# A change to a kernel

A Trainium2 kernel in raw Bass. Each change is traced through the code before it is run; then its result is given, and at the end why.

## The inputs

From the reference program:

~~~python
D_MODEL = 1024
BATCH = 1
SEQ = 256
DEPTH = 1
EPS = 1e-6
GRID_W = 64
D_MIX = D_MODEL
GLA_HEADS = 4
GLA_DK = 64
GLA_DV = 128
GLA_KEY_WIDTH = GLA_HEADS * GLA_DK
GLA_WIDTH = GLA_HEADS * GLA_DV
GLA_GATE_RANK = 16
GLA_GATE_NORM = 16.0
GLA_CHUNK = 64
ATT_HEADS = 8
ATT_KV_HEADS = 2
ATT_HEAD_DIM = 64
ATT_WIDTH = ATT_HEADS * ATT_HEAD_DIM
ATT_KV_WIDTH = ATT_KV_HEADS * ATT_HEAD_DIM
Q_BLOCK = 128
ROPE_THETA = 10000.0
N_GROUPS = 8
EXPERTS_PER_GROUP = 8
N_EXPERTS = N_GROUPS * EXPERTS_PER_GROUP
TOP_K = 2
D_EXPERT = 512
MOE_BLOCK = 128
IN_SIZES = (GLA_KEY_WIDTH, GLA_KEY_WIDTH, GLA_WIDTH, GLA_WIDTH,
            GLA_GATE_RANK, GLA_GATE_RANK,
            ATT_WIDTH, ATT_KV_WIDTH, ATT_KV_WIDTH)
D_IN = 2336
N_MEM = 256
NORM_EPS = 1e-6
NEG_INF = -1e30
MIX_WIDTH = D_MODEL
MOBA_WIDTH = MIX_WIDTH // 2
RET_WIDTH = MIX_WIDTH - MOBA_WIDTH
MOBA_HEAD_DIM = 64
MOBA_HEADS = MOBA_WIDTH // MOBA_HEAD_DIM
MOBA_BLOCK = 256
MOBA_TOPK = 3
MOBA_Q_BLOCK = 32
def setup_inputs(seed=0):
    out = dict(first_inputs(seed))
    for name, value in second_inputs(seed + 1).items():
        if name != "x":
            out[name + "_2"] = value
    return out
def setup_inputs(seed=0):
    import zlib
    import numpy as np
    out = dict(_drawn_inputs(seed))
    spreads = {}
    factors = {'gla_up_fwd_bias': 2.936,
     'gla_out_gain': 3.78,
     'q_norm_gain': 2.859,
     'k_norm_gain': 2.768,
     'b_group': 4.863,
     'b_expert': 5.897,
     'att_out_gain': 4.025,
     'norm2_gain': 2.816}
    for name, (base, spread) in spreads.items():
        noise = np.random.default_rng([zlib.crc32(name.encode()), seed]).standard_normal(out[name].shape)
        drawn = base * np.exp(spread * noise) if base else spread * noise
        out[name] = __import__('jax').numpy.asarray(drawn.astype(out[name].dtype))
    for name, factor in factors.items():
        out[name] = (out[name] * factor).astype(out[name].dtype)
    return out
~~~

## The kernel

This version passes the check below. Parts that the changes do not touch are left out, as marked.

~~~python
from contextlib import ExitStack
import numpy as np
import concourse.bass as bass
from concourse import mybir
F32 = mybir.dt.float32
I32 = mybir.dt.int32
ALU = mybir.AluOpType
ACT = mybir.ActivationFunctionType
AX = mybir.AxisListType
P = 128
SEQ, D = 256, 1024
TT = SEQ // P
KD = D // P
EPS = 1e-6
GLA_H, GLA_DK, GLA_DV, GLA_CHUNK, GLA_RANK = 4, 64, 128, 64, 16
GATE_NORM = 16.0
GQA_H, GQA_KV, HD = 8, 2, 64
NG, EPG, NE, F_EXP = 8, 8, 64, 512
D_IN = 2336
# ... lines 20 to 32 left out
NB = NE // BATCH
MAX_ROUNDS = SEQ // TOK
NEG = -1e30
# ... lines 36 to 40 left out
MOE_UNITS = [(part, q) for q in range(BATCH) for part in ("gate", "up", "down")]
assert len(MOE_UNITS) == 2 * RING
def shape_constants():
# ... lines 44 to 52 left out
    cols = {
        "ident": np.eye(P, dtype=f),
        "neghalf": np.full((P, 32), -0.5),
        "cum_f": np.concatenate([fwd.astype(f) - ref_f, fwd], 1),
        "cum_b": np.concatenate([bwd.astype(f) - ref_b, bwd], 1),
        "rest_f": same & (s > t),
        "rest_b": same & (s < t),
# ... lines 60 to 66 stand in the diff
    pos = np.arange(SEQ)
    inv = (f(10000.0) ** (-np.arange(0, 32, 2, dtype=f) / f(32))).astype(f)
    ang = np.concatenate([(pos // 64).astype(f)[:, None] * inv, (pos % 64).astype(f)[:, None] * inv], -1).astype(f)
    cos, sin = np.cos(ang).astype(f), np.sin(ang).astype(f)
    by_tile = lambda a: a.reshape(TT, P, -1).transpose(1, 0, 2).reshape(P, -1)
    cols["gqa_cos"] = by_tile(np.repeat(cos, 2, axis=1))
    cols["gqa_sin"] = by_tile(sin)
    cols["gqa_nsin"] = by_tile(-sin)
    at, n = {}, 0
    for name, a in cols.items():
        at[name] = (n, n + a.shape[1])
        n += a.shape[1]
    c1 = np.concatenate([np.asarray(a, f) for a in cols.values()], 1)
# ... lines 80 to 99 left out
    mask = np.concatenate([fwd, fwd, bwd, bwd], 1).astype(np.int32)
    return c1, at, c2, at2, mask
def build(nc, t_in, consts, out):
    c1_at, c2_at = consts["c1_at"], consts["c2_at"]
    with ExitStack() as ctx:
# ... lines 105 to 128 left out
        def S(name):
            name = counted.get(name, (name,))[0]
            if name not in sems:
                sems[name] = ctx.enter_context(nc.semaphore(name))
            return sems[name]
        def at(name, value):
            _, base, stride = counted.get(name, (name, 0, 1))
            return S(name), base + stride * value
# ... lines 137 to 139 left out
        xT_ = sb("xT", KD * SEQ)
        xT = xT_.rearrange("p (k s) -> p k s", k=KD)
        mix_ = sb("mix", TT * D)
        mix = mix_.rearrange("p (t d) -> p t d", t=TT)
        big = sb("big", 6144)
        aux = sb("aux", 7680)
        c1 = sb("c1", consts["c1"].shape[1])
        c2 = sb("c2", KD * SEQ)
        gla_mask = sb("gla_mask", 4 * P, I32)
        row_gain = sb("row_gain", 2 * D).rearrange("p (r d) -> p r d", r=2)
        col_gain = sb("col_gain", 6 * KD).rearrange("p (r k) -> p r k", r=6)
# ... lines 151 to 153 left out
        def C1(name, lo=0, hi=None):
            a, b = c1_at[name]
            return c1[:, a + lo:(b if hi is None else a + hi)]
        def C2(name, lo=0, hi=None):
            a, b = c2_at[name]
            return c2[:, a + lo:(b if hi is None else a + hi)]
        ident = C1("ident")
        bank = [ctx.enter_context(nc.psum_tensor(f"bank{i}", [P, 512], F32)) for i in range(8)]
# ... lines 162 to 171 left out
        gain_rows = aux[0:6 * KD, 4096:4096 + P]
# ... lines 173 to 181 left out
        small = big[:, TT * D_IN:6144]
# ... lines 183 to 185 left out
        gla_gain = sb("gla_gain", GLA_DV)[:, :]
        qk_gain = small[:, 768:896]
        att_gain = small[:, 896:1408]
# ... lines 189 to 199 left out
        def cut(n):
            cut_at[0] += n
            return big[:, cut_at[0] - n:cut_at[0]]
# ... lines 203 to 209 stand in the diff
        gate_of = cut(2 * NE).rearrange("p (t e) -> p t e", t=TT)
        place = cut(2 * NE).rearrange("p (t e) -> p t e", t=TT)
        slots_now = cut(TOK)
        rounds_f = cut(8)
        sel = cut(2 * P).rearrange("p (t s) -> p t s", t=TT)
        sel_gate = cut(2 * P).rearrange("p (t s) -> p t s", t=TT)
        sel_gateT = cut(2 * P)
        xg = cut(KD * P).rearrange("p (k s) -> p k s", k=KD)
        eg = cut(2 * P).rearrange("p (i c) -> p i c", i=2)
        hx = cut(2 * P).rearrange("p (i j f) -> p i j f", i=2, j=4)
# ... lines 220 to 281 left out
        def _(sp):
            for t in range(TT):
                sp.dma_start(x[:, t, :], x_rows[:, t, :]).then_inc(S(f"x_in{t}"), 16)
            for g, (c, n) in enumerate(IN_UNITS):
                src = chunks(t_in["w_in"][0])[:, :, c:c + n]
                dst = slot(g)[:, 0:KD * n].rearrange("p (k c) -> p k c", k=KD)
                if g == 0:
                    sp.dma_start(dst[:, 0:4, :], src[:, 0:4, :]).then_inc(S("w1_first"), 16)
                    sp.dma_start(dst[:, 4:8, :], src[:, 4:8, :]).then_inc(S("w1_in0"), 16)
                else:
                    sp.dma_start(dst, src).then_inc(S(f"w1_in{g}"), 16)
# ... lines 293 to 297 left out
            def moe_load(u, expert):
                part, _ = MOE_UNITS[u]
# ... lines 300 to 332 left out
            for u, (src, view, signal, value) in enumerate(post):
                if u < RING:
                    part, q = MOE_UNITS[u + RING]
                    sp.wait_ge(S("moe_d" if part == "down" else "moe_gu"), rounds * NE + (q + 2 - BATCH))
                else:
                    sp.wait_ge(*at(post[u - RING][2], post[u - RING][3]))
                dst = view(slot(G2 + u))
                if isinstance(src, tuple):
                    for w in range(2):
                        sp.dma_start(dst[:, :, w, :], src[w]).then_inc(S(f"w2_in{u % RING}"), 16)
                else:
                    h = src.shape[1] // 2
                    sp.dma_start(dst[:, 0:h, :], src[:, 0:h, :]).then_inc(S(f"w2_in{u % RING}"), 16)
                    sp.dma_start(dst[:, h:, :], src[:, h:, :]).then_inc(S(f"w2_in{u % RING}"), 16)
# ... lines 347 to 351 left out
        def _(pool):
            def load(dst, src, name):
                pool.dma_start(dst, src).then_inc(S(name), 16)
# ... lines 355 to 358 left out
            W = GLA_H * GLA_DK
            load(gate_up[0:16, 0:W], t_in["gla_up_fwd"][0], "gateup_in")
# ... lines 361 to 371 stand in the diff
            def rstd(name, n, width, col, ready):
                pool.wait_ge(*at(f"{name}_ss", ready))
                pool.tensor_scalar(stat[:, col:col + n], stat[:, col:col + n], 1.0 / width, EPS, ALU.mult,
                                   ALU.add).then_inc(S("pool_chain"), 1)
                pool_chain[0] += 1
                pool.wait_ge(*at("pool_chain", pool_chain[0]))
                pool.tensor_tensor(stat[:, col:col + n], stat[:, col:col + n], C1("neghalf", 0, n),
# ... lines 379 to 381 left out
                rstd_tile("n1", t, 0)
# ... lines 383 to 388 stand in the diff
                pool.wait_ge(*at("mm_rstd", t + 1))
# ... lines 390 to 393 left out
            load(row_gain[:, 1, :], t_in["final_gain"].rearrange("(o d) -> o d", o=1).to_broadcast([P, D]), "finalgain_in")
            rstd_tile("att", 0, 2, 512)
            for t in range(TT):
                rstd("gla", GLA_H, GLA_DV, 8 + GLA_H * t, t + 1)
# ... lines 398 to 427 left out
        def _(pe):
            def transposes(name, src, t, b0=None):
                if b0 is None:
                    pe.wait_ge(*at(f"{name}_n", t + 1))
                    b0 = 4 + 2 * t
                for k in range(KD):
                    i = pe.transpose(bank[b0 + k // 4][:, (k % 4) * P:(k % 4 + 1) * P],
                                     src[:, t, k * P:(k + 1) * P], ident)
                i.then_inc(S(f"{name}_tp"), 1)
            def wait_T(name, t):
                pe.wait_ge(*at(f"{name}_Ta", t + 1))
                pe.wait_ge(*at(f"{name}_Tv", t + 1))
# ... lines 440 to 451 left out
            def linear_T(name, g, rhsT, j0=0, tiles=slice(0, SEQ)):
                w = slot(g).rearrange("p (k c) -> p k c", k=KD)
                lo, hi = tiles.start, tiles.stop
# ... lines 455 to 500 left out
            def in_products():
# ... lines 502 to 515 stand in the diff
                                i.then_inc(S("in_mm"), 1)
                            yield
            def key_products():
# ... lines 519 to 521 left out
                for j in range(4):
# ... lines 523 to 525 left out
                    if j >= 2:
                        pe.wait_ge(*at("ck_ev", j - 1))
# ... lines 528 to 537 left out
            def project(n):
                for _ in range(n):
                    next(in_steps)
            def keys(n):
                for _ in range(n):
                    next(key_steps)
            pe.wait_ge(*at("c1_in", 16))
            for t in range(TT):
# ... lines 546 to 564 stand in the diff
                          stop=True).then_inc(S("gate_mm"), 1)
            project(12)
            def decay_sums(i4):
# ... lines 568 to 570 left out
                for t in range(TT):
                    i = pe.matmul(bank[6 + i4 % 2][:, t * SEQ:(t + 1) * SEQ],
                                  la[:, t, di * SEQ + r * P:di * SEQ + (r + 1) * P],
                                  C1("cum_f" if di == 0 else "cum_b"), start=True, stop=True)
                i.then_inc(S("sum_mm"), 1)
            pe.wait_ge(*at("c1_rest", 16))
# ... lines 577 to 590 left out
            for t in range(TT):
                pe.wait_ge(*at(f"in_ev{t}", 3))
# ... lines 593 to 628 left out
            def gqa_values(n):
                pe.wait_ge(*at("gqa_PT", n + 1))
                if n == 4:
                    pe.wait_ge(*at("att_o", 1))
# ... lines 633 to 651 left out
            def gla_chunk_kv(di):
                pe.wait_ge(*at("key_rest", di + 1))
                if di == 0:
                    pe.wait_ge(*at("gla_masked", GLA_H))
                    for t in range(TT):
                        pe.wait_ge(*at(f"in_ev{t}", 4))
# ... lines 658 to 669 left out
            def gla_out(t):
# ... lines 671 to 673 left out
                for h in range(GLA_H):
                    r, o = h // 2, 64 * (h % 2)
                    b = bank[6 + h % 2]
                    dst = b[:, r * P:(r + 1) * P]
# ... lines 678 to 691 left out
            for n in range(10):
# ... lines 693 to 707 left out
                    gla_chunk_kv(n - 4)
                if n in (6, 7):
# ... lines 710 to 723 stand in the diff
            wait_T("mix", 1)
            product("out", xT, 0, 1, slot(OUT_G[0]).rearrange("p (k c) -> p k c", k=KD))
# ... lines 726 to 728 left out
            keys(4)
# ... lines 730 to 733 left out
            for t in range(TT):
# ... lines 735 to 739 left out
                if t == 0:
                    keys(4)
            keys(12)
            pe.wait_ge(*at("picked", 1))
            pe.matmul(bank[3][:, 0:NE], C1("before"), picked[:, 0, :], start=True, stop=True)
            pe.matmul(bank[3][:, NE:2 * NE], C1("before"), picked[:, 1, :], start=True, stop=False)
            pe.matmul(bank[3][:, NE:2 * NE], C1("ones"), picked[:, 0, :], start=False, stop=True)
# ... lines 747 to 754 stand in the diff
            with pe.Fori(0, rounds) as c, pe.Fori(0, NB) as b:
                it = c * NB + b
                def arrive(part, q):
                    u = MOE_UNITS.index((part, q))
                    pe.wait_ge(*at(f"moe_in{u % RING}", it * 32 + 16 * (u // RING + 1)))
# ... lines 760 to 769 left out
                    i.then_inc(S("moe_gu"), 1)
                def down(q):
# ... lines 772 to 777 stand in the diff
                    for k in range(4):
                        for m in range(4):
                            i = pe.matmul(bank[6 + q % 2][TOK * m:TOK * (m + 1), 0:SEQ],
                                          hT[:, q % 2, TOK * k:TOK * (k + 1)], w[:, k, SEQ * m:SEQ * (m + 1)],
# ... lines 782 to 790 stand in the diff
                        i = pe.matmul(bank[2 + k // 4][:, (k % 4) * P:(k % 4 + 1) * P], xn[:, t, k * P:(k + 1) * P],
# ... lines 792 to 797 stand in the diff
                    hidden_pair(q)
                    down(q)
                pe.wait_ge(*at("moe_selT", it + 1))
                pe.wait_ge(*at("moe_y_a", it * BATCH + BATCH))
                pe.wait_ge(*at("moe_y_v", it * BATCH + BATCH))
                for half in range(2):
                    for t in range(TT):
                        n = 2 * half + t
                        if n >= 2:
                            pe.wait_ge(*at("moe_xadd", it * 4 + n))
# ... lines 808 to 932 left out
        def _(act):
            A = nc.scalar.activation
            act_chain = [0]
            def link(i):
                i.then_inc(S("act_chain"), 1)
                act_chain[0] += 1
                act.wait_ge(*at("act_chain", act_chain[0]))
# ... lines 940 to 946 left out
            def evac_T(name, gain=None, dst=xT, tiles=range(TT), b0=(4, 6)):
                for t in tiles:
                    act.wait_ge(*at(f"{name}_tp", t + 1))
                    src = bank[b0[t]]
                    if gain is None:
                        i = A(dst[:, 0:4, t * P:(t + 1) * P], src[:, :].rearrange("p (k s) -> p k s", k=4), ACT.Copy)
                    else:
                        for k in range(4):
                            i = A(dst[:, k, t * P:(t + 1) * P], src[:, k * P:(k + 1) * P], ACT.Copy,
                                  scale=col_gain[:, gain, k:k + 1])
                    i.then_inc(S(f"{name}_Ta"), 1)
            def softmax(name, units, pr, key_tiles, score_banks, tile0_out=None):
                heads, NSB, NPR = units // TT, len(score_banks), pr.shape[1]
                for n in range(units):
# ... lines 961 to 965 left out
                    w = key_tiles(n // heads) * P
# ... lines 967 to 981 stand in the diff
                act.wait_ge(*at("in_mm", 2 * u + 1))
                A(proj[:, 0, c:c + n], bank[0][:, 0:n], ACT.Copy, scale=stat[:, 0:1]).then_inc(S("in_ev0"), 1)
# ... lines 984 to 989 stand in the diff
                link(A(gate_tmp[:, 0, t, :], bank[6 + t][:, :], ACT.Abs))
            for t in range(TT):
                i = A(gate_tmp[:, 1, t, :], gate_tmp[:, 0, t, :], ACT.Exp, scale=-1.0)
# ... lines 993 to 995 left out
            for t in range(TT):
                A(gqa_tmp[:, t, :, :].rearrange("p h d -> p (h d)"), proj[:, t, C_AQ:C_AV], ACT.Square
                  ).then_inc(S("gqa_sq"), 1)
            for t in range(TT):
                A(gate_tmp[:, 0, t, :], gate_tmp[:, 1, t, :], ACT.Ln, bias=1.0).then_inc(S("gate_ln"), 1)
# ... lines 1001 to 1027 left out
            def gla_copies(t):
                act.wait_ge(*at("gla_o", t + 1))
                for odd in range(2):
                    src = bank[6 + odd][:, 0:2 * P].rearrange("p (r d) -> p r d", r=2)
                    for dst, f, name in ((o_gla[:, t, :], ACT.Copy, "gla_oc"), (gate_tmp[:, 1, t, :], ACT.Square, "gla_sq")):
                        A(dst.rearrange("p (r o d) -> p r o d", r=2, o=2)[:, :, odd, :], src, f).then_inc(S(name), 1)
            def att_squares(t):
                act.wait_ge(*at("att_o", t + 1))
                square("att", o_att, 2, mem_junk[:, :, 0:512], t)
# ... lines 1037 to 1040 left out
            in_evac(4)
            gqa_exp(6)
# ... lines 1043 to 1059 stand in the diff
                square("n2", x, 4, mix, t)
                evac_T("n2", 5, tiles=(t,), b0=(4, 4))
                act.wait_ge(*at("n2_rstd", t + 1))
                A(xn[:, t, :].rearrange("p (k q) -> p q k", k=KD), x[:, t, :].rearrange("p (q k) -> p q k", k=KD), ACT.Copy,
                  scale=stat[:, 4 + t:5 + t]).then_inc(S("n2_n"), 1)
            act.wait_ge(*at("route_d", 1))
            A(rg[1], rg[0], ACT.Exp).then_inc(S("route_e"), 1)
            act.wait_ge(*at("route_d", 2))
            A(rs[6], rs[5], ACT.Exp).then_inc(S("route_e"), 1)
            for j in range(2, 4):
                keys(j)
            act.wait_ge(*at("moegain_in", 16))
            act.wait_ge(*at("rounds_ready", 1))
# ... lines 1073 to 1084 stand in the diff
                    act.wait_ge(*at("moe_d", it * BATCH + q + 1))
                    for m in range(2):
                        i = A(y_batch[TOK * q:TOK * (q + 1), SEQ * m:SEQ * (m + 1)],
                              bank[6 + q % 2][TOK * m:TOK * (m + 1), 0:SEQ], ACT.Copy)
                    i.then_inc(S("moe_y_a"), 1)
            squares("fin", x, 6, mix, lambda t: act.wait_ge(*at("moe_x", 1)))
            def evac_even(name, n, dst_of, bank_of, scale=1.0):
                for u in range(n):
                    act.wait_ge(*at(f"{name}_mm", 2 * u + 1))
                    A(dst_of(u), bank_of(u), ACT.Copy, scale=scale).then_inc(S(f"{name}_ev0"), 1)
            def two_chunks(dst, j):
                return dst[:, 2 * j:2 * j + 2, :].rearrange("p k s -> p (k s)")
            squares("pm", x, 38, mix, lambda t: act.wait_ge(*at("x_final", t + 1)))
# ... lines 1098 to 1101 left out
            A(two_chunks(r_qT, 0), bank[0][:, :], ACT.Copy).then_inc(S("r_T"), 1)
            act.wait_ge(*at("in2_mm", 11))
            A(proj2[:, 0, IN2_UNITS[5]:IN2_UNITS[5] + 512], bank[2][:, :], ACT.Copy).then_inc(S("in2_ev0"), 1)
            for r in range(2):
# ... lines 1106 to 1108 left out
                A(two_chunks(m_qT, r), bank[4 + r][:, :], ACT.Copy, scale=HD ** -0.5).then_inc(S("m_T"), 1)
# ... lines 1110 to 1112 left out
            A(ret_g, proj2[:, :, C_RG:C_RG + 512], ACT.Silu).then_inc(S("rg_silu"), 1)
            act.wait_ge(*at("ret_o", TT))
            for t in range(TT):
                A(r_square[:, t, :], bank[t][:, :], ACT.Square).then_inc(S("ret_sq"), 1)
            for t in range(TT):
                A(ret_o[:, t, :], bank[t][:, :], ACT.Copy).then_inc(S("ret_oc"), 1)
            softmax("moba", 16, m_probs, lambda t: t + 1, (2, 3, 0, 1))
            evac_T("mix2")
            def y_half(name, t):
                for u in range(2):
                    act.wait_ge(*at(f"{name}_mm", 2 * t + u + 1))
                    A(y[:, t, 512 * u:512 * (u + 1)], bank_y(name, u, t)[:, :], ACT.Copy).then_inc(S(f"{name}_ev{t}"), 1)
# ... lines 1125 to 1141 left out
            for j in range(KF):
# ... lines 1143 to 1145 left out
                A(ff_e[:, j % 4, :], bank[j % 4][:, 0:SEQ], ACT.Silu).then_inc(S("ff_silu"), 1)
# ... lines 1147 to 1150 left out
        def _(dve):
            V = nc.vector
            dve_chain = [0]
            def link(i):
                i.then_inc(S("dve_chain"), 1)
                dve_chain[0] += 1
                dve.wait_ge(*at("dve_chain", dve_chain[0]))
# ... lines 1158 to 1166 left out
            def evac_T(name, gain=None, dst=xT, tiles=range(TT), b0=(4, 6)):
                for t in tiles:
                    dve.wait_ge(*at(f"{name}_tp", t + 1))
                    src = bank[b0[t] + 1]
                    if gain is None:
                        i = V.tensor_copy(dst[:, 4:8, t * P:(t + 1) * P], src[:, :].rearrange("p (k s) -> p k s", k=4))
                    else:
                        i = V.tensor_tensor(dst[:, 4:8, t * P:(t + 1) * P], src[:, :].rearrange("p (k s) -> p k s", k=4),
                                            col_gain[:, gain, 4:8].unsqueeze(2).to_broadcast([P, 4, P]), ALU.mult)
                    i.then_inc(S(f"{name}_Tv"), 1)
# ... lines 1177 to 1191 left out
                output(1)
            def plain_max(name, score_banks):
# ... lines 1194 to 1200 stand in the diff
            def in_evac(u):
                c, n = IN_UNITS[u]
                dve.wait_ge(*at("in_mm", 2 * u + 2))
                V.tensor_scalar(proj[:, 1, c:c + n], bank[1][:, 0:n], stat[:, 1:2], None, ALU.mult
                                ).then_inc(S("in_ev1"), 1)
            in_evac(0)
# ... lines 1207 to 1212 stand in the diff
            qk = proj[:, :, C_AQ:C_AV].rearrange("p t (h d) -> p t h d", d=HD)
            dve.wait_ge(*at("gqa_sq", TT))
            V.tensor_reduce(stat[:, 16:16 + TT * NH].rearrange("p (t h) -> p t h", t=TT), gqa_tmp, AX.X, ALU.add
                            ).then_inc(S("gqa_ss"), 1)
            dve.wait_ge(*at("qkgain_in", 32))
            for a, b, g in ((0, GQA_H, 0), (GQA_H, NH, HD)):
                gain = qk_gain[:, g:g + HD].unsqueeze(1).unsqueeze(1).to_broadcast([P, TT, b - a, HD])
# ... lines 1220 to 1225 left out
            dve.wait_ge(*at("c1_rest", 16))
# ... lines 1227 to 1254 left out
            def gla_mask_scores(h):
                dve.wait_ge(*at("gla_sc", h + 1))
                V.copy_predicated(scores[:, h, :], gla_mask[:, :], bank[6 + h % 2][:, :]).then_inc(S("gla_masked"), 1)
# ... lines 1258 to 1272 left out
            def gqa_max(n):
                t, h = n // 4, GQA_PAIRS[n % 4][0]
                dve.wait_ge(*at("gqa_sc", n + 1))
                V.tensor_reduce(negmax[:, 8 * t + h:8 * t + h + 3:2], bank[2 + n % 2][:, :].rearrange("p (j s) -> p j s", j=2),
                                AX.X, ALU.max, negate=True).then_inc(S("gqa_nm"), 1)
# ... lines 1278 to 1282 left out
            def gqa_output(t):
                dve.wait_ge(*at("gqa_pv", 4 * (t + 1)))
                link(V.reciprocal(ersum[:, 8 * t:8 * t + 8], esum[:, 8 * t:8 * t + 8]))
                V.tensor_tensor(o_att[:, t, :].rearrange("p (h d) -> p h d", d=HD),
                                bank[5][:, :].rearrange("p (h d) -> p h d", d=HD),
                                ersum[:, 8 * t:8 * t + 8].unsqueeze(2).to_broadcast([P, 8, HD]), ALU.mult
                                ).then_inc(S("att_o"), 1)
            def gla_squares_sum(t):
                dve.wait_ge(*at("gla_sq", 2 * (t + 1)))
                V.tensor_reduce(stat[:, 8 + 4 * t:12 + 4 * t], gate_tmp[:, 1, t, :].rearrange("p (h d) -> p h d", h=GLA_H),
                                AX.X, ALU.add).then_inc(S("gla_ss"), 1)
# ... lines 1294 to 1298 left out
            def mix_tile(t):
                dve.wait_ge(*at("att_rstd", t + 1))
                V.scalar_tensor_tensor(mix[:, t, 512:1024], o_att[:, t, :], stat[:, 2 + t:3 + t], att_gain, ALU.mult, ALU.mult)
                dve.wait_ge(*at("gg_silu", t + 1))
                V.tensor_tensor(mix[:, t, 0:512], o_gla[:, t, :], gla_sg[:, t, :], ALU.mult).then_inc(S("mix_n"), 1)
# ... lines 1304 to 1318 left out
            dve.wait_ge(*at("mask_in", 16))
# ... lines 1320 to 1332 left out
            gqa_output(0)
# ... lines 1334 to 1338 left out
            dve.wait_ge(*at("glagain_in", 16))
            gla_squares_sum(0)
# ... lines 1341 to 1353 stand in the diff
                V.tensor_tensor(xs, xs, bank[(2 * u + t) % 4][:, :], ALU.add).then_inc(S(f"{name}_ev{t}"), 1)
            add_out("out", 0, 0)
            add_out("out", 0, 1)
            add_out("out", 1, 0)
            evac_T("n2", 5, tiles=(0,), b0=(4, 4))
            add_out("out", 1, 1)
            evac_T("n2", 5, tiles=(1,), b0=(4, 4))
            for t in range(TT):
                dve.wait_ge(*at("route_mm", t + 1))
                dve.wait_ge(*at("n2_rstd", t + 1))
                i = V.scalar_tensor_tensor(logits[:, t, :], bank[t][:, 0:72], stat[:, 4 + t:5 + t], b_route, ALU.mult, ALU.add)
# ... lines 1365 to 1371 stand in the diff
                link(V.tensor_reduce(top, src, AX.X, ALU.max))
                link(V.tensor_tensor(tmp, src, over(top, n), ALU.is_equal))
                link(V.tensor_tensor(tmp, tmp, rank, ALU.mult))
                link(V.tensor_reduce(rs[11], tmp, AX.X, ALU.max))
# ... lines 1376 to 1389 stand in the diff
            link(V.reciprocal(rs[4], rs[3]))
            dve.wait_ge(*at("route_e", 2))
            link(V.tensor_scalar(rs[7], rs[6], 1.0, None, ALU.add))
# ... lines 1393 to 1409 stand in the diff
            V.memset(stat[:, 123:124], 0.0).then_inc(S("moe_d"), 1)
# ... lines 1411 to 1437 stand in the diff
                    for q in range(BATCH):
                        dve.wait_ge(*at("moe_e", it * BATCH + q + 1))
# ... lines 1440 to 1443 left out
                        dve.wait_ge(*at("moe_h", it * BATCH + q + 1))
                        V.transpose(hT[:, q % 2, :], hx[:, q % 2, :, :].rearrange("p j f -> p (j f)")
                                    ).then_inc(S("moe_hT"), 1)
                        dve.wait_ge(*at("moe_d", it * BATCH + q + 1))
# ... lines 1448 to 1451 left out
                    for n in range(4):
                        half, t = n // 2, n % 2
# ... lines 1454 to 1460 stand in the diff
            V.memset(stat[:, 121:122], 0.0).then_inc(S("moe_x"), 1)
# ... lines 1462 to 1485 left out
            for c0, nh, hw, name in ((C_MQ, 2 * MOBA_H, 8, "moba"), (C_RQ, 2 * RET_H, 32, "ret")):
                v = proj2[:, :, c0:c0 + nh * HD].rearrange("p t (h d) -> p t h d", d=HD)
                lo, hi = v[:, :, :, 0:hw], v[:, :, :, hw:2 * hw]
# ... lines 1489 to 1497 left out
                V.tensor_tensor(hi, tmp[2], tmp[3], ALU.add).then_inc(S("rope"), 1)
# ... lines 1499 to 1511 left out
            V.tensor_reduce(stat[:, 40:48], r_square[:, :, :].rearrange("p t (h d) -> p (t h) d", h=RET_H), AX.X,
                            ALU.add).then_inc(S("ret_ss"), 1)
# ... lines 1514 to 1541 left out
            def add_normed(of, col, row, signal, t):
# ... lines 1543 to 1545 left out
                V.tensor_tensor(x[:, t, :], x[:, t, :], y[:, t, :], ALU.add).then_inc(S(signal), 1)
# ... lines 1547 to 1582 left out
def kernel(**inputs):
# ... lines 1584 to 1586 left out
    arrays, t_in = {}, {}
# ... lines 1588 to 1591 left out
        t_in[name] = dram(f"in_{name}_dram", np.ascontiguousarray(inputs[name]))
    c1, c1_at, c2, c2_at, mask = shape_constants()
    consts = {"c1": dram("const_1", c1), "c2": dram("const_2", c2), "mask": dram("const_mask", mask),
# ... lines 1595 to 1599 left out
~~~

## The check

Each version is built for the chip and then run in the instruction-level simulator with its race detector on. The run must end, and the outputs must be finite and agree with the reference within bounds. A version can fail by a data race, a semaphore race, a deadlock, NaN or inf, wrong values, a read of memory that it has not written, or a refusal by the build. The simulator fills memory that was never written with NaN and refuses most reads of bytes that still belong to an earlier tile.

## Change 1, to the kernel above

~~~diff
--- before.py
+++ after.py
@@ -60,7 +60,6 @@
         "before": s < t,
         "ones": np.ones((P, P)),
         "rank8": np.tile(NG - np.arange(NG), (P, 1)),
-        "rank64": np.tile(NE - np.arange(NE), (P, 1)),
         "slot": np.tile(np.arange(TOK), (P, 1)),
         "rounds": np.tile(TOK * np.arange(1, MAX_ROUNDS), (P, 1)),
     }
@@ -203,7 +202,8 @@
         w_route = aux[:, 6144:6144 + KD * 72].rearrange("p (k e) -> p k e", k=KD)
         b_route = aux[:, 6720:6792]
         logits = cut(2 * 72).rearrange("p (t e) -> p t e", t=TT)
-        rt = [cut(128).rearrange("p (t e) -> p t e", t=TT) for _ in range(5)]
+        rt = [cut(128).rearrange("p (t e) -> p t e", t=TT) for _ in range(3)]
+        r8 = [cut(16).rearrange("p (t e) -> p t e", t=TT) for _ in range(6)]
         rg = [cut(16).rearrange("p (t e) -> p t e", t=TT) for _ in range(4)]
         rs = [cut(TT) for _ in range(12)]
         picked = cut(2 * NE).rearrange("p (t e) -> p t e", t=TT)
@@ -361,11 +361,8 @@
             load(gate_up[16:32, W:2 * W], t_in["gla_up_bwd"][0], "gateup_in")
             load(gate_up[32:33, 0:W], t_in["gla_up_fwd_bias"], "gateup_in")
             load(gate_up[32:33, W:2 * W], t_in["gla_up_bwd_bias"], "gateup_in")
-            load(gla_mask[:, :], consts["mask"], "mask_in")
-            load(gla_gain, t_in["gla_out_gain"][0:1, :].to_broadcast([P, GLA_DV]), "glagain_in")
             load(qk_gain[:, 0:HD], t_in["q_norm_gain"][0:1, :].to_broadcast([P, HD]), "qkgain_in")
             load(qk_gain[:, HD:], t_in["k_norm_gain"][0:1, :].to_broadcast([P, HD]), "qkgain_in")
-            load(att_gain, t_in["att_out_gain"][0:1, :].to_broadcast([P, 512]), "attgain_in")
             pool_chain = [0]
             def rstd_tile(name, t, col, width=D):
                 rstd(name, 1, width, col + t, t + 1)
@@ -383,6 +380,9 @@
             pool.wait_ge(*at("w1_in0", 16))
             for t in range(TT):
                 load(mem[:, t, :], mem_rows[:, t, :], f"mem_in{t}")
+            load(gla_mask[:, :], consts["mask"], "mask_in")
+            load(gla_gain, t_in["gla_out_gain"][0:1, :].to_broadcast([P, GLA_DV]), "glagain_in")
+            load(att_gain, t_in["att_out_gain"][0:1, :].to_broadcast([P, 512]), "attgain_in")
             load(moe_gain, t_in["norm2_gain"][0].rearrange("(p k) -> p k", p=P), "moegain_in")
             for t in range(TT):
                 rstd_tile("mm", t, 36)
@@ -502,14 +502,14 @@
                 for u, (c, n) in enumerate(IN_UNITS):
                     w = slot(u)[:, 0:KD * n].rearrange("p (k c) -> p k c", k=KD)
                     pe.wait_ge(*at("w1_first" if u == 0 else f"w1_in{u}", 16))
-                    for t in range(TT):
-                        if u == 0:
+                    for lo, t in (((0, 0), (0, 1), (4, 0), (4, 1)) if u == 0 else ((0, 0), (0, 1))):
+                        if u > 0:
+                            pe.wait_ge(*at(f"in_ev{t}", u))
+                        elif lo == 0:
                             wait_T("n1", t)
-                        else:
-                            pe.wait_ge(*at(f"in_ev{t}", u))
-                        for k in range(KD):
-                            if (u, t, k) == (0, 0, 4):
-                                pe.wait_ge(*at("w1_in0", 16))
+                        elif t == 0:
+                            pe.wait_ge(*at("w1_in0", 16))
+                        for k in range(lo, lo + 4 if u == 0 else KD):
                             i = pe.matmul(bank[t][:, 0:n], xT[:, k, t * P:(t + 1) * P], w[:, k, :], start=(k == 0),
                                           stop=(k == KD - 1))
                             if k == KD - 1:
@@ -546,19 +546,22 @@
                 pe.wait_ge(*at(f"x_in{t}", 16))
                 transposes("n1", x, t, 4 + 2 * t)
                 if t == 0:
-                    pe.wait_ge(*at("colgain_in", 96))
-                    pe.transpose(bank[3][:, 0:6 * KD], gain_rows, ident[0:6 * KD, 0:6 * KD]).then_inc(S("colgain_tp"), 1)
+                    pe.wait_ge(*at("firstgain_in", 16))
+                    pe.transpose(bank[3][:, 0:KD], gain_rows[0:KD, :], ident[0:KD, 0:KD]).then_inc(S("colgain_tp"), 1)
             project(24)
             for t in range(TT):
                 pe.wait_ge(*at(f"in_ev{t}", 1))
             for t in range(TT):
                 i = pe.transpose(bank[6][0:32, t * P:(t + 1) * P], proj[:, t, C_Z:C_Z + 32], ident)
             i.then_inc(S("zT_tp"), 1)
+            pe.wait_ge(*at("colgain_in", 80))
+            pe.transpose(bank[7][:, 0:6 * KD], gain_rows, ident[0:6 * KD, 0:6 * KD]).then_inc(S("colgain_tp"), 1)
             for t in range(TT):
                 pe.wait_ge(*at("mm_n", t + 1))
                 transposes("mm", mem, t, 2 + 2 * t)
             project(6)
             pe.wait_ge(*at("zT_ev", 1))
+            pe.wait_ge(*at("colgain", 2))
             pe.wait_ge(*at("gateup_in", 64))
             for t in range(TT):
                 pe.matmul(bank[6 + t][:, :], zT[0:33, t * P:(t + 1) * P], gate_up[0:33, :], start=True,
@@ -710,14 +713,13 @@
                     gla_out(n - 6)
                 if n >= 8:
                     keys(8)
-            pe.wait_ge(*at("att_o", TT))
             pe.wait_ge(*at("mix_n", 1))
-            transposes("mix", mix, 0, 4)
-            keys(8)
-            wait_T("mix", 0)
+            transposes("mix", mix, 0, 2)
+            keys(10)
             pe.wait_ge(*at("mix_n", 2))
             transposes("mix", mix, 1, 4)
-            keys(8)
+            keys(10)
+            wait_T("mix", 0)
             for u in range(2):
                 pe.wait_ge(*at(f"w1_in{OUT_G[u] % RING}", 32))
                 product("out", xT, u, 0, slot(OUT_G[u]).rearrange("p (k c) -> p k c", k=KD))
@@ -747,8 +749,7 @@
             pe.matmul(bank[3][:, 2 * NE:3 * NE], C1("ones"), picked[:, 0, :], start=True, stop=False)
             pe.matmul(bank[3][:, 2 * NE:3 * NE], C1("ones"), picked[:, 1, :], start=False, stop=True
                       ).then_inc(S("place_mm"), 1)
-            keys(12)
-            pe.wait_ge(*at("ck_ev", 4))
+            keys(8)
             pe.wait_ge(*at("n2_n", TT))
             pe.wait_ge(*at("rounds_ready", 1))
             rounds = pe.value_load(rounds_i[0:1, 0:1], min_val=1, max_val=MAX_ROUNDS)
@@ -772,6 +773,8 @@
                     arrive("down", q)
                     w = slot(PRE_UNITS + MOE_UNITS.index(("down", q))).rearrange("p (k c) -> p k c", k=4)
                     pe.wait_ge(*at("moe_hT", it * BATCH + q + 1))
+                    if q == 0:
+                        pe.wait_ge(*at("ck_ev", 4))
                     if q >= 2:
                         pe.wait_ge(*at("moe_y_a", it * BATCH + q - 1))
                         pe.wait_ge(*at("moe_y_v", it * BATCH + q - 1))
@@ -782,9 +785,6 @@
                                           start=(k == 0), stop=(k == 3), tile_position=(0, TOK * m))
                     i.then_inc(S("moe_d"), 1)
                 pe.wait_ge(*at("moe_sel", it + 1))
-                for t in range(TT):
-                    i = pe.transpose(bank[5][:, t * P:(t + 1) * P], sel_gate[:, t, :], ident)
-                i.then_inc(S("moe_selT_tp"), 1)
                 pe.wait_ge(*at("moe_xadd", it * 4 + 1))
                 for k in range(KD):
                     for t in range(TT):
@@ -792,6 +792,10 @@
                                       sel[:, t, :], start=(t == 0), stop=(t == TT - 1))
                     if k % 4 == 3:
                         i.then_inc(S("moe_xg_mm"), 1)
+                pe.wait_ge(*at("moe_selg", it + 1))
+                for t in range(TT):
+                    i = pe.transpose(bank[5][:, t * P:(t + 1) * P], sel_gate[:, t, :], ident)
+                i.then_inc(S("moe_selT_tp"), 1)
                 pe.wait_ge(*at("moe_xg_a", it + 1))
                 pe.wait_ge(*at("moe_xg_v", it + 1))
                 for q in range(BATCH):
@@ -967,15 +971,17 @@
                     src = bank[score_banks[n % NSB]][:, 0:w] if name != "moba" else pr[:, n % NPR, 0:w]
                     A(pr[:, n % NPR, 0:w], src, ACT.Exp, bias=negmax[:, n:n + 1],
                       accum_out=esum[:, n:n + 1]).then_inc(S(f"{name}_exp"), 1)
+            act.dma_start(gain_rows[0:KD, :], t_in["norm1_gain"][0].rearrange("(k p) -> k p", p=P)
+                          ).then_inc(S("firstgain_in"), 16)
             act.dma_start(c1[:, 0:P + 32], consts["c1"][:, 0:P + 32]).then_inc(S("c1_in"), 16)
-            for r, name in enumerate(("norm1_gain", "g_pre_mix_2", "g_mem_2", "g_pre_cross_2", "g_pre_ffn_2",
+            for r, name in enumerate(("g_pre_mix_2", "g_mem_2", "g_pre_cross_2", "g_pre_ffn_2",
                                       "norm2_gain")):
-                act.dma_start(gain_rows[KD * r:KD * (r + 1), :], t_in[name][0].rearrange("(k p) -> k p", p=P)
+                act.dma_start(gain_rows[KD * (r + 1):KD * (r + 2), :], t_in[name][0].rearrange("(k p) -> k p", p=P)
                               ).then_inc(S("colgain_in"), 16)
             squares("n1", x, 0, mix, lambda t: act.wait_ge(*at(f"x_in{t}", 16)))
-            act.dma_start(c1[:, P + 32:], consts["c1"][:, P + 32:]).then_inc(S("c1_rest"), 16)
             act.wait_ge(*at("colgain", 1))
             evac_T("n1", 0)
+            act.dma_start(c1[:, P + 32:], consts["c1"][:, P + 32:]).then_inc(S("c1_rest"), 16)
             act.wait_ge(*at("n1_rstd", 1))
             def in_evac(u):
                 c, n = IN_UNITS[u]
@@ -984,6 +990,7 @@
             in_evac(0)
             squares("mm", mem, 36, mem_junk, lambda t: act.wait_ge(*at(f"mem_in{t}", 16)))
             in_evac(1)
+            act.wait_ge(*at("colgain", 2))
             evac_T("mm", 2, memT, b0=(2, 4))
             for t in range(TT):
                 act.wait_ge(*at("gate_mm", t + 1))
@@ -1043,17 +1050,17 @@
             gla_copies(0)
             gqa_exp(7)
             gla_copies(1)
-            for t in range(TT):
-                att_squares(t)
+            att_squares(0)
             for t in range(TT):
                 act.wait_ge(*at(f"in_ev{t}", 5))
                 A(gla_sg[:, t, :], proj[:, t, C_GG:C_GG + 512], ACT.Silu).then_inc(S("gg_silu"), 1)
+            att_squares(1)
             def keys(j):
                 act.wait_ge(*at("ck_mm", j + 1))
                 A(c_kT[:, 2 * j:2 * j + 2, :].rearrange("p k s -> p (k s)"), bank[6 + j % 2][:, :], ACT.Copy
                   ).then_inc(S("ck_ev"), 1)
             keys(0)
-            evac_T("mix", b0=(4, 4))
+            evac_T("mix", b0=(2, 4))
             keys(1)
             for t in range(TT):
                 act.wait_ge(*at(f"out_ev{t}", 2))
@@ -1073,12 +1080,12 @@
             rounds = act.value_load(rounds_i[0:1, 0:1], min_val=1, max_val=MAX_ROUNDS)
             with act.Fori(0, rounds) as c, act.Fori(0, NB) as b:
                 it = c * NB + b
-                act.wait_ge(*at("moe_selT_tp", it + 1))
-                A(sel_gateT, bank[5][:, 0:SEQ], ACT.Copy).then_inc(S("moe_selT"), 1)
                 act.wait_ge(*at("moe_xg_mm", it * 2 + 1))
                 for k in range(4):
                     i = A(xg[:, k, :], bank[2][:, k * P:(k + 1) * P], ACT.Copy, scale=moe_gain[:, k:k + 1])
                 i.then_inc(S("moe_xg_a"), 1)
+                act.wait_ge(*at("moe_selT_tp", it + 1))
+                A(sel_gateT, bank[5][:, 0:SEQ], ACT.Copy).then_inc(S("moe_selT"), 1)
                 for q in range(BATCH):
                     act.wait_ge(*at("moe_gu", it * BATCH + q + 1))
                     A(eg[:, q % 2, :], bank[q % 2][:, 0:P], ACT.Silu).then_inc(S("moe_e"), 1)
@@ -1194,7 +1201,7 @@
                 return lambda n: V.tensor_reduce(negmax[:, n:n + 1], bank[score_banks[n % len(score_banks)]][:, 0:SEQ], AX.X, ALU.max,
                                                  negate=True).then_inc(S(f"{name}_nm"), 1)
             dve.wait_ge(*at("colgain_tp", 1))
-            V.tensor_copy(col_gain[:, :, :].rearrange("p r k -> p (r k)"), bank[3][:, 0:6 * KD]).then_inc(S("colgain"), 1)
+            V.tensor_copy(col_gain[:, 0, :], bank[3][:, 0:KD]).then_inc(S("colgain"), 1)
             dve.wait_ge(*at("colgain", 1))
             evac_T("n1", 0)
             dve.wait_ge(*at("n1_rstd", 2))
@@ -1207,6 +1214,9 @@
             dve.wait_ge(*at("zT_one", 1))
             dve.wait_ge(*at("zT_tp", 1))
             V.tensor_copy(zT[0:32, :], bank[6][0:32, 0:SEQ]).then_inc(S("zT_ev"), 1)
+            dve.wait_ge(*at("colgain_tp", 2))
+            V.tensor_copy(col_gain[:, 1:, :].rearrange("p r k -> p (r k)"), bank[7][:, KD:6 * KD]).then_inc(S("colgain"), 1)
+            dve.wait_ge(*at("colgain", 2))
             evac_T("mm", 2, memT, b0=(2, 4))
             in_evac(1)
             NH = GQA_H + GQA_KV
@@ -1341,13 +1351,13 @@
             gqa_PT(7)
             gla_norm(0)
             in_evac(4)
-            gqa_output(1)
             dve.wait_ge(*at("attgain_in", 16))
             gla_squares_sum(1)
+            mix_tile(0)
             gla_norm(1)
-            mix_tile(0)
+            gqa_output(1)
             mix_tile(1)
-            evac_T("mix", b0=(4, 4))
+            evac_T("mix", b0=(2, 4))
             def add_out(name, t, u):
                 xs = x[:, t, 512 * u:512 * (u + 1)]
                 dve.wait_ge(*at(f"{name}_mm", 2 * t + u + 1))
@@ -1365,7 +1375,6 @@
             link(i)
             lg, le = logits[:, :, 0:NG], logits[:, :, NG:]
             rank8 = C1("rank8").unsqueeze(1).to_broadcast([P, TT, NG])
-            rank64 = C1("rank64").unsqueeze(1).to_broadcast([P, TT, NE])
             def over(v, n):
                 return v.unsqueeze(2).to_broadcast([P, TT, n])
             def first_max(dst, src, n, rank, top, tmp):
@@ -1376,14 +1385,19 @@
                 link(V.tensor_tensor(dst, tmp, over(rs[11], n), ALU.is_equal))
             first_max(rg[2], lg, NG, rank8, rs[0], rg[3])
             V.tensor_tensor(rg[0], lg, over(rs[0], NG), ALU.subtract).then_inc(S("route_d"), 1)
-            link(V.tensor_scalar(rg[3], rg[2], -NEG, NEG, ALU.mult, ALU.add))
+            of_group = rg[2].unsqueeze(3).to_broadcast([P, TT, NG, EPG])
+            def spread(dst, small):
+                return V.tensor_tensor(dst.rearrange("p t (g e) -> p t g e", g=NG), of_group,
+                                       small.unsqueeze(2).to_broadcast([P, TT, NG, EPG]), ALU.mult)
             link(V.tensor_tensor(rt[0].rearrange("p t (g e) -> p t g e", g=NG), le.rearrange("p t (g e) -> p t g e", g=NG),
-                                 rg[3].unsqueeze(3).to_broadcast([P, TT, NG, EPG]), ALU.add))
-            first_max(rt[1], rt[0], NE, rank64, rs[1], rt[2])
-            link(V.scalar_tensor_tensor(rt[3].rearrange("p t e -> p (t e)"), rt[1].rearrange("p t e -> p (t e)"), -3e38,
-                                        rt[0].rearrange("p t e -> p (t e)"), ALU.mult, ALU.add))
-            first_max(rt[4], rt[3], NE, rank64, rs[2], rt[2])
-            V.tensor_tensor(picked, rt[1], rt[4], ALU.add).then_inc(S("picked"), 1)
+                                 of_group, ALU.mult))
+            link(V.tensor_reduce(r8[0], rt[0].rearrange("p t (g e) -> p t e g", g=NG), AX.X, ALU.add))
+            first_max(r8[1], r8[0], EPG, rank8, rs[1], r8[2])
+            link(V.scalar_tensor_tensor(r8[3].rearrange("p t e -> p (t e)"), r8[1].rearrange("p t e -> p (t e)"), -3e38,
+                                        r8[0].rearrange("p t e -> p (t e)"), ALU.mult, ALU.add))
+            first_max(r8[4], r8[3], EPG, rank8, rs[2], r8[2])
+            link(V.tensor_tensor(r8[5], r8[1], r8[4], ALU.add))
+            spread(picked, r8[5]).then_inc(S("picked"), 1)
             V.tensor_tensor(rs[5], rs[2], rs[1], ALU.subtract).then_inc(S("route_d"), 1)
             dve.wait_ge(*at("route_e", 1))
             link(V.tensor_reduce(rs[3], rg[1], AX.X, ALU.add))
@@ -1393,17 +1407,18 @@
             link(V.reciprocal(rs[8], rs[7]))
             link(V.tensor_tensor(rs[9], rs[4], rs[8], ALU.mult))
             link(V.tensor_tensor(rs[10], rs[9], rs[6], ALU.mult))
-            link(V.tensor_tensor(rt[1], rt[1], over(rs[9], NE), ALU.mult))
-            link(V.tensor_tensor(rt[4], rt[4], over(rs[10], NE), ALU.mult))
-            link(V.tensor_tensor(gate_of, rt[1], rt[4], ALU.add))
             dve.wait_ge(*at("place_mm", 1))
-            link(V.tensor_tensor(rt[0], bank[3][:, 0:2 * NE].rearrange("p (t e) -> p t e", t=TT), picked, ALU.mult))
-            link(V.tensor_scalar(rt[2], picked, -1.0, None, ALU.add))
-            link(V.tensor_tensor(place, rt[0], rt[2], ALU.add))
             link(V.tensor_reduce(rs[3][0:1, 0:1], bank[3][0:1, 2 * NE:3 * NE], AX.X, ALU.max))
             link(V.tensor_scalar(rounds_f[0:1, 0:7], C1("rounds")[0:1, :], rs[3][0:1, 0:1], 1.0, ALU.is_lt, ALU.add,
                                  accum_out=rounds_f[0:1, 7:8]))
             V.tensor_copy(rounds_i[0:1, 0:1], rounds_f[0:1, 7:8]).then_inc(S("rounds_ready"), 1)
+            V.tensor_scalar(rt[2], picked, -1.0, None, ALU.add)
+            link(V.tensor_tensor(rt[0], bank[3][:, 0:2 * NE].rearrange("p (t e) -> p t e", t=TT), picked, ALU.mult))
+            V.tensor_tensor(place, rt[0], rt[2], ALU.add)
+            V.tensor_tensor(r8[1], r8[1], over(rs[9], EPG), ALU.mult)
+            link(V.tensor_tensor(r8[4], r8[4], over(rs[10], EPG), ALU.mult))
+            link(V.tensor_tensor(r8[1], r8[1], r8[4], ALU.add))
+            spread(gate_of, r8[1])
             link(V.tensor_copy(slots_now, C1("slot")))
             V.memset(stat[:, 120:121], 0.0).then_inc(S("moe_xadd"), 1)
             V.memset(stat[:, 122:123], 0.0).then_inc(S("moe_gu"), 1)
@@ -1411,27 +1426,24 @@
             dve.wait_ge(*at("moegain_in", 16))
             dve.wait_ge(*at("rounds_ready", 1))
             rounds = dve.value_load(rounds_i[0:1, 0:1], min_val=1, max_val=MAX_ROUNDS)
-            LINKS = TT
             with dve.Fori(0, rounds) as c:
                 with dve.Fori(0, NB) as b:
                     it = c * NB + b
-                    links = [0]
-                    def mlink(i):
-                        i.then_inc(S("moe_chain"), 1)
-                        links[0] += 1
-                        dve.wait_ge(*at("moe_chain", it * LINKS + links[0]))
                     for t in range(TT):
-                        mlink(V.tensor_tensor(
+                        i = V.tensor_tensor(
                             sel[:, t, :].rearrange("p (q j) -> p q j", q=BATCH),
                             slots_now.unsqueeze(1).to_broadcast([P, BATCH, TOK]),
                             place[:, t, bass.ds(b * BATCH, BATCH)].unsqueeze(2).to_broadcast([P, BATCH, TOK]),
-                            ALU.is_equal))
+                            ALU.is_equal)
+                    i.then_inc(S("moe_sel"), 1)
+                    dve.wait_ge(*at("moe_sel", it + 1))
+                    for t in range(TT):
                         i = V.tensor_tensor(
                             sel_gate[:, t, :].rearrange("p (q j) -> p q j", q=BATCH),
                             sel[:, t, :].rearrange("p (q j) -> p q j", q=BATCH),
                             gate_of[:, t, bass.ds(b * BATCH, BATCH)].unsqueeze(2).to_broadcast([P, BATCH, TOK]),
                             ALU.mult)
-                    i.then_inc(S("moe_sel"), 1)
+                    i.then_inc(S("moe_selg"), 1)
                     dve.wait_ge(*at("moe_xg_mm", it * 2 + 2))
                     V.tensor_tensor(xg[:, 4:8, :], bank[3][:, :].rearrange("p (k s) -> p k s", k=4),
                                     moe_gain[:, 4:8].unsqueeze(2).to_broadcast([P, 4, P]), ALU.mult).then_inc(S("moe_xg_v"), 1)
@@ -1454,7 +1466,6 @@
                         xs = x[:, t, half * 512:(half + 1) * 512]
                         dve.wait_ge(*at("moe_cmb", it * 4 + n + 1))
                         V.tensor_tensor(xs, xs, bank[2 + n % 2][:, :], ALU.add).then_inc(S("moe_xadd"), 1)
-                    assert links[0] == LINKS
                 V.tensor_scalar(slots_now, slots_now, float(TOK), None, ALU.add).then_inc(S("moe_round"), 1)
                 dve.wait_ge(*at("moe_round", c + 1))
             dve.wait_ge(*at("moe_xadd", rounds * (4 * NB) + 1))
~~~

### Trace

1. Hunks in order.
- `rank64` leaves c1.
- `rt` goes from 5 to 3 buffers, and six 16-wide `r8` are cut from `big`.
- Pool: the mask, gla and att gain loads move after the mem loads.
- PE: unit 0 runs in k-halves. The gain transpose is split between banks 3 and 7. Mix tile 0 goes to banks 2/3, and `att_o` TT is no longer waited for. Key steps are redistributed, and `ck_ev` 4 moves into `down`. The gate transpose moves after the gather, behind `moe_selg`.
- ACT: `firstgain_in`, five `colgain_in` loads, `c1_rest` later, `att_squares(1)` after the silus, `evac_T` at (2,4), and xg before selT.
- DVE: two `col_gain` copies, mix reordered, routing on 8 columns, `rounds_ready` earlier, and sel/sel_gate signalled apart.

2. Cuts. 640 columns become 384+96, so later cuts move down by 160 and space shrinks. `rank8` has 8 columns, equal to EPG. `ident` and `neghalf` are still the first P+32 columns of c1. Name lookup relocates the others.

3. Gains. Row 0 block: `firstgain_in` 16 covers rows 0:8, and bank 3 gets 8 columns. The other five names go to `KD * (r + 1)`, rows 8 to 48, giving 5*16 = 80, which PE awaits. Gain indices 2 and 5 still name g_mem_2 and norm2_gain. The second copy takes columns 8:48 to `col_gain[:, 1:]`. Could bank 7 still be read as n1 tile 1? PE passed `wait_T("n1", 1)` inside `project(24)`. The gate matmul into bank 7 follows `colgain` 2. mm transposes reuse bank 3 after n1_Tv, which DVE raises after its `colgain` 1 wait. ACT waits for `colgain` 2 before the mm evacuation.

4. gain_rows now lives longer, until after `project(24)`. Which writer could land in aux 4096:4224 first? ACT's mm squares write `mem_junk` without waiting for `colgain` 2. The placement of `mem_junk` and `mem` is left out, so this cannot be settled from the print. gate_tmp is written only after `gate_mm`, hence after `colgain` 2.

5. Input unit 0. Trips are (k 0..3, t0), (0..3, t1), (4..7, t0), (4..7, t1): 16 yields, as before. The two open accumulation groups are in banks 0 and 1, so neither start clears the other's bits; the Trainium skill's PSUM page limits a clear to its own bank. `w1_in0` is awaited before k=4. in_mm still rises for t0 and then t1. Later units keep range(0, 8) for each t. `project(24)` ends with in_mm 3, enough for ACT's `in_evac(1)`.

6. Late loads. c1_rest is issued after n1 evacuation, and PE and DVE both wait for 16. mask_in, glagain_in and attgain_in keep their DVE waits. Beside its own steps, the pool's earlier waits need only c1_in, n1 and w1_in0, so there is no cycle.

7. Mix. DVE: `gla_squares_sum(1)`, `mix_tile(0)`, `gla_norm(1)`, `gqa_output(1)`, `mix_tile(1)`. `mix_tile(0)` needs att_rstd 1, fed by `att_squares(0)` after att_o 1, already given, and gg_silu 1, which needs in_ev 5 from the earlier `in_evac(4)`. `att_squares(1)` needs att_o 2, which DVE raises after PE's last value product, and PE issues that ahead of its mix_n waits. The pool takes att 0 and then both gla tiles; gla_ss 2 precedes `gla_norm(1)`. No cycle appears.

8. Does dropping `att_o` TT expose bank 5? Tile 0 now writes banks 2/3. Their last printed readers, gqa max and exp 7, precede gqa_PT 8, which PE awaited in its last value product. Tile 1 writes 4/5 after mix_n 2, which DVE raises after `gqa_output(1)` read bank 5. Evacuations read 2/4 on ACT and 3/5 on DVE. The out product for u=1 uses banks 2/3 after `wait_T("mix", 0)`.

9. Key steps. Before: 16+8+8+4+4+12+12 = 64. After: 16+10+10+4+4+12+8 = 64. Step 32 is now crossed before the out product and needs ck_ev 1. ACT's `keys(0)` follows att_o 2 and precedes the mix evacuation, so it arrives. Step 48 needs ck_ev 2; ACT runs `keys(1)` before n2. The last eight steps end at 64, and `down(0)` waits for ck_ev 4 before touching bank 6; bank 7 comes at q=1. Gather and hidden work print no use of 6/7.

10. Routing. rg[2] is one-hot, so `of_group * le` summed over g gives the chosen group's eight logits exactly. The second pick subtracts 3e38 from the first, which is finite. `spread` puts r8[5] back in the chosen group. The tie rule by descending rank is the same within a group. rg[2] is not overwritten before `gate_of`. Unlinked `rt[2]`, `place`, r8[1] and `gate_of` are each followed by a linked DVE op before use; the printed DVE queue is FIFO.

11. `rounds_ready` now precedes DVE's read of place counts in bank 3. Can PE overwrite bank 3? Its gather waits for moe_sel 1 and moe_xadd 1, both raised after that read. The memset increments of moe_gu and moe_d also precede any PE increment, since PE needs moe_sel first.

12. Expert loop. it=0: DVE raises moe_sel 1, waits for it, and forms sel_gate, moe_selg 1. PE gathers in 2/3, then transposes to bank 5. ACT evacuates xg and then selT, matching PE's order. For it=1 and the last trip, sel_gate is rewritten after DVE passed moe_cmb of the previous trip, later than those transposes. Bank 5 is rewritten after PE waited for moe_selT. sel_gateT is rewritten after a transpose that follows the previous combine. Each new semaphore rises once per trip, so it+1 holds.

13. Weighing. No printed line yields a fault. The riskiest new access is the late read of gain_rows, with only `mem_junk`'s hidden placement open. For the printed PSUM changes, `wait_T("mix", 0)` and the moe_sel wait close banks 2/3. The forecast is a pass.

Verdict before the run: it passes the check (chance of passing: 74 in 100).

### Result

The version passed the check. It also gave the right result on a Trainium2 chip.

## Why change 1 passed

A near version failed with a data race:

~~~text
RaceCondition: Single-core race (core 0)
READ(xT) without proper synchronization with prior op WRITE(xT) which is Activation instruction #84, but this READ is only synchronized with Activation instructions through #83.
Prior Instruction I-2755 : ACT Activation wait:S[all_tp]>=5 out=[dt.float32@xT_set:[[2048, 128], [256, 4], [1, 128]]] in=[dt.float32@bank2_set:[[512, 128], [1, 512]], 0, 1, 0] func=ActivationFunctionType.Copy  update:S[all_Ta]++1
[cut]
~~~

From that version to this one:

~~~diff
--- before.py
+++ after.py
@@ -720,4 +720,5 @@
             transposes("mix", mix, 1, 4)
             keys(10)
+            wait_T("mix", 0)
             for u in range(2):
                 pe.wait_ge(*at(f"w1_in{OUT_G[u] % RING}", 32))
~~~

The riskiest place is the first "out" product. It reads tile 0 of `xT`, which ACT and DVE fill in `evac_T("mix", b0=(2, 4))`. The change moves `wait_T("mix", 0)` from between the two mix transposes to a point after the second `keys(10)`. The product loop follows it, while `wait_T("mix", 1)` comes only later. `wait_T` awaits both `mix_Ta` and `mix_Tv`, so it covers ACT's chunks 0:4 and DVE's chunks 4:8.

The near version lacked only that line. Its message names a READ of `xT` that was ordered only through Activation #83. The unsynchronised write, #84, is a Copy from bank2 under `all_tp` >= 5. That count fits two n1, two mm and the first mix transposes, hence mix tile 0. The reader is likely the "out" matmul. The key steps reach 16+10+10 = 36 and cross step 32, so PE awaits `ck_ev` 1. That orders PE only behind ACT's `keys(0)`, likely #83, which stands just before the mix evacuation.

The rule comes from the message: a cross-engine read needs synchronisation with the writing engine through the write, not only through an earlier instruction. The same wait precedes any u=1 write into banks 2/3, where tile 0 was transposed. DVE's half without the wait was not named by the printed message.

The trace in hindsight. Step 8 decided the matter: it placed the "out" product behind `wait_T("mix", 0)`. It credited that line only with banks 2/3, though, and never stated that tile 0 of `xT` must be complete before the first product reads it. Step 9 noticed that `ck_ev` 1 comes before the mix evacuation but did not conclude that this wait cannot stand in for the `xT` wait. Step 13 ranked `gain_rows` as riskiest instead.

Step 4 left the placement of `mem_junk` and `mem` open; the pass shows no harmful overlap under the check, and the chip result was also right. Step 8 also leaned on left-out lines for when the last value product runs and for the banks of `product`.

To carry over. When a wait for transposed data is moved later past other work, check that it still precedes the first matmul reading that tile, for both evacuating engines, and that no intervening wait (here `ck_ev` 1) is mistaken for it.
